# A change to a kernel

A Trainium2 kernel in raw Bass. Each change is traced through the code before it is run; then its result is given, and at the end why.

## The inputs

From the reference program:

~~~python
D_MODEL = 1024
BATCH = 1
SEQ = 1024
DEPTH = 1
CHUNK = 64
Q_BLOCK = 128
MEM_LEN = 256
NORM_EPS = 1e-6
MIX_WIDTH = D_MODEL
MLA_WIDTH = MIX_WIDTH // 2
RWKV_WIDTH = MIX_WIDTH - MLA_WIDTH
MLA_HEADS = 8
MLA_V_DIM = MLA_WIDTH // MLA_HEADS
MLA_NOPE_DIM = MLA_V_DIM
MLA_ROPE_DIM = MLA_NOPE_DIM // 2
MLA_Q_RANK = 3 * D_MODEL // 16
MLA_KV_RANK = D_MODEL // 8
ROPE_THETA = 10000.0
RWKV_HEAD = 64
RWKV_HEADS = RWKV_WIDTH // RWKV_HEAD
DECAY_RANK = 32
ICL_RANK = 32
GATE_RANK = 96
VRES_RANK = 32
GN_EPS = 64e-5
CA_HEADS = 4
CA_HEAD_DIM = D_MODEL // CA_HEADS
D_FF = 4 * D_MODEL
MLA_COLS = MLA_Q_RANK + MLA_KV_RANK + MLA_ROPE_DIM
RWKV_COLS0 = 3 * RWKV_WIDTH + DECAY_RANK + ICL_RANK + GATE_RANK
RWKV_COLS = RWKV_COLS0 + VRES_RANK
IN_COLS0 = MLA_COLS + RWKV_COLS0
IN_COLS = MLA_COLS + RWKV_COLS
kernel_name = "hybrid_mla_rwkv7_stream_encoder"
~~~

The reference program's inputs, by name, type and shape:

~~~text
x: float32 [1, 1024, 1024]
mem: float32 [1, 256, 1024]
positions: int32 [1, 1024]
mix_norm: float32 [1, 1024]
w_in_first: float32 [1024, 2048]
w_in_rest: float32 [0, 1024, 2080]
shift_mu_first: float32 [1696]
shift_mu_rest: float32 [0, 1728]
mla_q_norm: float32 [1, 192]
mla_w_uq: float32 [1, 192, 768]
mla_kv_norm: float32 [1, 128]
mla_w_ukv: float32 [1, 128, 1024]
mla_out_norm: float32 [1, 512]
rwkv_w0: float32 [1, 512]
rwkv_w2: float32 [1, 32, 512]
rwkv_a0: float32 [1, 512]
rwkv_a2: float32 [1, 32, 512]
rwkv_g2: float32 [1, 96, 512]
rwkv_v0: float32 [0, 512]
rwkv_v2: float32 [0, 32, 512]
rwkv_k_k: float32 [1, 512]
rwkv_k_a: float32 [1, 512]
rwkv_r_k: float32 [1, 8, 64]
rwkv_ln_w: float32 [1, 512]
rwkv_ln_b: float32 [1, 512]
w_out: float32 [1, 1024, 1024]
ca_norm: float32 [1, 1024]
mem_norm: float32 [1024]
ca_wq: float32 [1, 1024, 1024]
ca_wkv: float32 [1, 1024, 2048]
ca_wo: float32 [1, 1024, 1024]
mlp_norm: float32 [1, 1024]
mlp_w_up: float32 [1, 1024, 4096]
mlp_w_down: float32 [1, 4096, 1024]
final_norm: float32 [1024]
~~~

## The kernel

This version passes the check below. Parts that the changes do not touch are left out, as marked.

~~~python
from contextlib import ExitStack
import math
import numpy as np
import concourse.bass as bass
from concourse import mybir
F32 = mybir.dt.float32
F32R = mybir.dt.float32r
I32 = mybir.dt.int32
ACT = mybir.ActivationFunctionType
ALU = mybir.AluOpType
AX_X = mybir.AxisListType.X
P = 128
D = 1024
S = 1024
KT = D // P
NW = S // P
HALF = 512
MEM = 256
CH = 64
NC = S // CH
# ... lines 21 to 28 stand in the diff
CA_HEADS = 4
QR, KVR, ROPE = 192, 128, 32
EPS = 1e-6
GN_EPS = 64e-5
EXPM05 = math.exp(-0.5)
MLA_SCALE = (HD + ROPE) ** -0.5
CA_SCALE = 256 ** -0.5
CA_STEPS = 4 * CA_HEADS
MAGIC = 12582912.0
T_CQ, T_CQWA, T_CKV, T_GK, T_R, T_K, T_V = 0, 1, 2, 3, 4, 8, 12
V_MIX, V_CA, V_MLP, V_FIN, V_MEM, V_MU = 0, 8, 16, 24, 32, 40
V_QN, V_KVN, V_ON = 56, 58, 59
V_W0, V_A0, V_KK, V_KA, V_RK, V_LW, V_LB = 63, 67, 71, 75, 79, 83, 87
NV = 91
C_ID, C_MS, C_ML, C_BQ, C_SEL, C_E1, C_E2, C_BO, C_BM, C_RA, C_RB = (
    0, 150, 534, 662, 918, 1174, 1302, 1430, 1558, 1686, 1814)
C_GE, C_ONE, C_INV, C_SGN, C_NH, C_PI2, C_EPS = 128, 129, 130, 131, 132, 148, 149
C_CV = C_SEL + P
NCON = 1942
SPARE = 1280
U_IN, U_OUT, U_Q, U_O, U_MLP, U_MK, U_MV = 0, 16, 24, 32, 40, 104, 112
GEMMS, PARTS, ROWS = 9, 7, 4
P1, P2, P6, P7, P4, P5, P3 = range(PARTS)
SLOT_END = GEMMS * PARTS * ROWS
W_RING, X_RING, PS_BANKS = 6, 8, 6
DIRECT = 5
FILL = 6
PROJ_TILE = [T_CQ, T_CQWA, T_CKV, T_GK] + [t + p for p in range(PAIRS) for t in (T_R, T_K, T_V)]
MIXED = ((0, 0), (1, 5), (2, 6), (3, 7), (4, 2), (5, 4), (6, 3), (7, 1))
V_BANKS = ((7, 2), (3, 4))
V_EARLY, K_EARLY = 3, 4
V_TILES = (0, 1, 2, 4, 7, 3, 5, 6)
def constants():
    c = np.zeros((P, NCON), np.float32)
    i = np.arange(P)
    part, free = i[:, None], i[None, :]
    same = part // CH == free // CH
    row, col = i[:, None] % CH, np.arange(CH)[None, :]
    c[:, C_ID:C_ID + P] = np.eye(P)
    for n in range(3):
        c[:, C_MS + CH * n:C_MS + CH * n + CH] = (row < col) if n == 1 else (row <= col)
    c[:, C_ML:C_ML + CH] = col < row
    for n in range(LEVELS):
        m = BLK << n
        c[:, C_BQ + CH * n:C_BQ + CH * n + CH] = (
            (row // (2 * m) == col // (2 * m)) & (row % (2 * m) < m) & (col % (2 * m) >= m))
    for h in range(2):
        c[:, C_SEL + CH * h:C_SEL + CH * h + CH] = part == col + HD * h
    c[:, C_CV:C_CV + P] = np.eye(P) - same / HD
    r = np.arange(ROPE)
    half = ROPE // 2
    for base in (64, 96):
        c[96 + r, C_E1 + base + r] = 1.0
        c[96 + half + r[:half], C_E2 + base + r[:half]] = -1.0
        c[96 + r[:half], C_E2 + base + half + r[:half]] = 1.0
    c[:, C_BO:C_BO + P] = same
    c[:, C_BM:C_BM + P] = same / HD
    c[:, C_GE] = GN_EPS
    c[:, C_ONE] = 1.0
    c[:, C_EPS] = EPS
    inv = (10000.0 ** (-np.arange(0, ROPE, 2) / ROPE)).astype(np.float32)
# ... lines 90 to 102 left out
def fill_plan():
    plan, left, u, half, owed = {}, 24, FILL, 1, 0
    for h in range(MLA_HEADS):
# ... lines 106 to 119 left out
        self.sem, self.names, self.n = semaphore, names, len(names)
# ... lines 121 to 123 left out
    def at(self, name, turn=0):
        return (turn + 1) * self.n + self.pos[name]
# ... lines 126 to 129 left out
def build(nc, x_t, mem_t, pos, wall, vecs, con_d, headw, wv_d, lora_d, out_t):
    with ExitStack() as ctx:
# ... lines 132 to 144 left out
        proj, hid, sbx, memr = overlay(("proj", [P, 16, S], F32), ("hid", [P, KT, 2, S], F32R),
                                       ("sbx", [P, 16384], F32), ("memr", [P, 16384], F32R))
# ... lines 147 to 163 left out
        PS = ctx.enter_context(nc.psum_tensor("PS", [P, 8, HALF], F32))
# ... lines 165 to 185 left out
        o_places = [hs_[:, 7168:8192], proj[:, T_K, :], proj[:, T_K + 1, :], o_stage[:, :]]
        o_dram = nc.dram_tensor("o_dram", (PAIRS, P, S), F32, kind="Internal").ap()
        def place(n):
            return sa[:, 1024 * n:1024 * n + 1024]
        rAR = [sa[:, 2048 * n:2048 * n + 2048].rearrange("p (w a t) -> p w a t", w=NW, a=2) for n in range(2)]
        rB, rBh, rKh = ([place(b + n) for n in range(2)] for b in (4, 6, 8))
        rT1, rW, rWi, rA, rKK = (place(n) for n in range(10, 15))
        rStep = step[:, :]
        rBV = [proj[:, t, :] for t in (T_CQ, T_CKV, T_V, T_V + 1)]
# ... lines 195 to 218 left out
        def mixed(t):
            return o_places[t] if t < 4 else proj[:, T_R + t - 4, :]
        cQ = sbx[:, 0:8192].rearrange("p (k t) -> p k t", k=KT)
        mem_raw = [place(4), place(6)]
        mem_sq = [place(8), step[:, :]]
# ... lines 224 to 247 left out
        o_stored, o_loaded = sem("o_stored"), sem("o_loaded")
# ... lines 249 to 304 left out
        def bank_at(place):
            return (place + 4) % PS_BANKS
# ... lines 307 to 340 left out
        mx_gained, part_done, part_kept, mh_squared = (
            sem("mx_gained"), sem("part_done"), sem("part_kept"), sem("mh_squared"))
        f_squared, f_added, f_pe, f_act, f_dve = (
            sem("f_squared"), sem("f_added"), sem("f_pe"), sem("f_act"), sem("f_dve"))
        ws, ev = [f"s1_0_{j}" for j in range(ROWS)], []
        for g in range(SLOT_END):
            n, part, j = part_of(g)
            if part == P1:
                ws += [f"s2_{n}_{j}"]
            if part == P2:
                ws += [f"s4_{n}_{j}"]
            if part == P6:
                ws += [f"s3_{n}_{j}"]
            if part == P3 and n < GEMMS - 1:
                ws += [f"s1_{n + 1}_{j}"]
        W_SUM = Steps(sem("w_sum"), ws)
        X_SUM = Steps(sem("x_sum"), [f"t{t}_{n}_{k}" for n in range(GEMMS) if not is_up(n) or n == 1
                                     for t in (3, 2, 4, 1) for k in range(ROWS)])
        for g in range(SLOT_END):
            n, part, j = part_of(g)
            kinds = {P1: ["e"], P2: ["e"], P6: ["e"], P7: ["e", "va", "vb"], P4: ["e"], P5: ["e", "u", "vc"], P3: ["e"]} if not is_up(n) else {P1: [], P2: ["e", "r"], P6: ["e"], P7: ["e"], P4: ["e", "r"], P5: ["u", "e", "r"], P3: ["e", "r"]}
            ev += [f"{x}{part}_{n}_{j}" for x in kinds[part]]
        EV = Steps(sem("part_out"), ev)
        def squared(n, part, j):
            return 16 * (n // 2) + ROWS * {P2: 0, P4: 1, P5: 2, P3: 3}[part] + j + 1
        MP_ACT = Steps(sem("mla_pre_act"), ["sin", "cos", "sq1", "sq2", "sq3", "lkv", "lq", "fkv", "fq", "cqu"])
        MP_DVE = Steps(sem("mla_pre_dve"), ["posf", "ang", "turns", "m1", "r1", "m2", "r2", "clamp", "abs",
                                            "one", "csc", "css", "ckv", "kr1", "kr2", "kr",
                                            "cq0", "cq1"])
        MP_PE = Steps(sem("mla_pre_pe"), ["skv", "sq", "e12"])
        m_pe, m_act, m_dve, m_pool = ["qp0", "kp0", "vp0"], ["k0", "v0"], ["q0"], []
        for h in range(MLA_HEADS):
            p, last = h // 2 - 1, h == MLA_HEADS - 1
            for q in range(NW):
                m_pe += [f"s{h}_{q}"] + [f"t{h}_{q - 1}"] * (q >= 1) + [f"o{h}_{q - 2}"] * (q >= 2)
                m_act += [f"e{h}_{q}"] + [f"t{h}_{q - 1}"] * (q >= 1) + [f"oc{h}_{q // 2 - 1}"] * (q in (3, 5, 7))
                m_dve += [f"m{h}_{q}"]
                if p >= 0 and h % 2:
                    m_pe += [f"sp{p}_0", f"sp{p}_1"] * (q == 0)
                    m_dve += [f"ot{p}_0", f"ot{p}_1"] * (q == 1)
                m_dve += [f"o{h}_{q // 2 - 1}"] * (q in (3, 5, 7))
                if p >= 0 and h % 2 == 0:
                    m_pe += [f"sm{p}"] * (q == 1)
                    m_dve += [f"s2{p}", f"vr{p}"] * (q == 1)
            m_pe += [f"qp{h + 1}"] * (not last) + [f"t{h}_7"] + [f"kp{h + 1}"] * (not last) + [f"o{h}_6", f"o{h}_7"]
            m_pe += [f"vp{h // 2 + 1}"] * (h % 2 == 1 and not last)
            m_act += [f"t{h}_7"] + [f"k{h + 1}"] * (not last) + [f"oc{h}_3"] + [f"v{h // 2 + 1}"] * (h % 2 == 1 and not last)
            m_dve += [f"q{h + 1}"] * (not last) + [f"o{h}_3"]
            m_pool += [f"sq{h // 2}", f"pw{h // 2}"] * (h % 2 == 1)
        p = PAIRS - 1
        m_dve += [f"s2{p}", f"vr{p}", f"ot{p}_0", f"ot{p}_1"]
        m_pe += [f"sm{p}", f"sp{p}_0", f"sp{p}_1"]
        def o_banks(p):
            return (3, 1, 3) if p < PAIRS - 1 else (6, 6, 6)
        M_PE, M_ACT, M_DVE, M_POOL = (Steps(sem("mla_pe"), m_pe), Steps(sem("mla_act"), m_act),
                                      Steps(sem("mla_dve"), m_dve), Steps(sem("mla_pool"), m_pool))
        rp_act, rp_dve = sem("rwkv_set_act"), sem("rwkv_set_dve")
        def each(names):
            return [f"{x}_{n}" for n in range(PAIRS) for x in names]
        P_PE = Steps(sem("prep_pe"), each(["lw0", "lw1", "la0", "la1", "ks0", "ks1", "al0", "al1", "al2", "al3",
                                           "rk0", "rk1"]))
# ... lines 402 to 409 stand in the diff
        O_DVE = Steps(sem("post_dve"), each(["yn", "yb", "out0", "out1"]))
        l_pe, l_act, l_dve, l_pool = ["sc0_0", "sc0_1", "tok0_0", "tok0_1", "akv0_0", "akv0_1"], [], ["sc0_0", "sc0_1"], []
        l_act += [f"{x}0_{w}" for w in range(2) for x in ("ag", "bk", "vz")] + [f"akv0_{w}" for w in range(2)]
        for lv in range(LEVELS):
            for x in ("q", "z"):
                l_pe += [f"{x}{lv}_0_{w}" for w in range(2)]
                l_dve += [f"{x}{lv}_0_{w}" for w in range(2)]
        for p in range(PAIRS):
            for g in range(NW // 2):
                ab = [f"{p}_{2 * g + k}" for k in range(2)]
                more = g < NW // 2 - 1 or p < PAIRS - 1
                nx = [f"{p}_{2 * g + 2 + k}" if g < NW // 2 - 1 else f"{p + 1}_{k}" for k in range(2)]
                for x in ("pg", "ry"):
                    l_act += [f"{x}{v}" for v in ab]
                l_pe += [f"{x}{v}" for x in ("pg", "lo") for v in ab] + [f"{x}{v}" for v in ab for x in ("ry", "mn")]
                l_pool += [f"dg{v}" for v in ab]
                l_dve += [f"mt{p}_{g}"]
                for k in range(4):
                    c = 4 * g + k
                    if c < NC - 1:
                        l_dve += [f"st{p}_{c}"]
                    l_pe += ([f"y{p}_{c}", f"st{p}_{c}"] if k == 0 else
                             [f"st{p}_{c}", f"y{p}_{c}"] if c < NC - 1 else [f"y{p}_{c}"])
                    if more:
                        doubling = [f"{'qz'[k % 2]}{k // 2}_{v}" for v in nx]
                        l_pe += doubling + [f"sc{nx[k]}" if k < 2 else f"tok{nx[k - 2]}"]
                        l_dve += doubling
                    if more and k < 2:
                        l_dve += [f"sc{nx[k]}"]
                    if k == 3:
                        l_act += [f"y{p}_{g}"]
                    if more and k >= 2:
                        l_act += [f"{x}{nx[k - 2]}" for x in ("ag", "bk", "vz")]
                if more:
                    l_pe += [f"akv{v}" for v in nx]
                    l_act += [f"akv{v}" for v in nx]
        L_PE, L_ACT, L_DVE, L_POOL = (Steps(sem("loop_pe"), l_pe), Steps(sem("loop_act"), l_act),
                                      Steps(sem("loop_dve"), l_dve), Steps(sem("loop_pool"), l_pool))
        def following(p, g, k):
            return (p, 2 * g + 2 + k) if g < NW // 2 - 1 else (p + 1, k)
        def places(g, k):
            return range(11 * g + 7 + 2 * k, 11 * g + 9 + 2 * k)
        def place_of(p, s):
            return (p, s) if s < SLOTS else (p + 1, s - SLOTS)
        def beside_heads(h, q):
            i = 9 * (h - BESIDE) + q
            if h < BESIDE:
# ... lines 457 to 463 stand in the diff
                                             + ([f"o{g // 2 - 1}_{g % 2}"] if g >= 2 else [])
                                             + ([f"t{g}"] if g < CA_STEPS else [])])
        C_ACT = Steps(sem("ca_act"), [x for g in range(CA_STEPS) for x in
                                      [f"e{g}"] + ([f"h{g // 2 - 2}"] if g % 2 == 0 and g >= 4 else [])]
                      + [f"h{CA_STEPS // 2 - 2}", f"h{CA_STEPS // 2 - 1}"])
        C_DVE = Steps(sem("ca_dve"), ["m0", "b0"] + [x for g in range(CA_STEPS) for x in
                                                     ([f"c{g - 1}"] if g else []) + [f"r{g}", f"p{g}"]
                                                     + ([f"m{g + 1}", f"b{g + 1}"] if g < CA_STEPS - 1 else [])
]
                      + [f"c{CA_STEPS - 1}"])
        STEPS = (MP_ACT, MP_DVE, MP_PE, M_PE, M_ACT, M_DVE, M_POOL, P_PE, P_ACT, P_DVE, P_POOL, O_PE, O_ACT, O_DVE,
                 L_PE, L_ACT, L_DVE, L_POOL, C_PE, C_ACT, C_DVE, W_SUM, X_SUM, EV)
        block = ctx.enter_context(nc.Block())
        @block.sync
        def _(sp):
            def weights(u0, n):
                with sp.Fori(0, n // 2) as i:
                    for k in range(2):
                        sp.wait_ge(w_split, 2 * i + (u0 + k + 1))
                        sp.dma_start(wraw[:, k, :], wall[bass.ds(2 * i + (u0 + k), 1)].rearrange(
                            "a p n -> (a p) n")).then_inc(raw_loaded[k], 16)
            for kt in range(KT):
                sp.dma_start(H[:, kt, :], x_t[kt]).then_inc(x_loaded[kt], 16)
            sp.dma_start(vec[:, :], vecs).then_inc(vec_loaded, 16)
            sp.dma_start(con[:, 0:NCON], con_d).then_inc(con_loaded, 16)
            weights(U_IN, 4)
            sp.wait_ge(zeros_made, 1)
            for k in (1, 2):
                sp.dma_start(matrices[k], zeros).then_inc(zeros_stored, 16)
            def head_weights(p):
                if p == 0:
                    sp.wait_ge(x_summed, 2)
                else:
                    sp.wait_ge(M_PE.sem, M_PE.at(f"kp{2 * p - 1}", -1))
                sp.dma_start(headw_sb, headw[p]).then_inc(headw_loaded, 16)
                sp.dma_start(wv_sb, wv_d[:, P * p:P * p + P]).then_inc(wv_loaded, 16)
            def weight(u):
                sp.wait_ge(w_split, u + 1)
                sp.dma_start(wraw[:, u % 2, :], wall[u]).then_inc(raw_loaded[u % 2], 16)
            def store_o(p):
                sp.wait_ge(M_DVE.sem, M_DVE.at(f"ot{p}_1", -1))
                sp.dma_start(o_dram[p], o_stage[:, :]).then_inc(o_stored, 16)
            head_weights(0)
            sp.wait_ge(xn_ready, KT)
            sp.dma_start(posi, pos.broadcast_to([P, S])).then_inc(pos_loaded, 16)
            for u in range(4, 11):
                weight(u)
            head_weights(1)
            for u in range(11, 15):
                weight(u)
            head_weights(2)
            store_o(0)
            weight(15)
            store_o(1)
            head_weights(3)
            def lora_first(n):
                if n >= 1:
                    sp.wait_ge(P_PE.sem, P_PE.at(f"la1_{n - 1}", -1))
                else:
                    sp.wait_ge(acc_ready, U_OUT + 2)
                sp.dma_start(lora_wa, lora_d[n, :, 0:2 * P]).then_inc(lora_loaded, 16)
            def lora_gate(m):
                if m >= 2:
                    sp.wait_ge(O_PE.sem, O_PE.at(f"lg1_{m - 2}", -1))
                sp.dma_start(lora_g[m % 2], lora_d[m, :, 2 * P:3 * P]).then_inc(gate_loaded, 16)
            def blocks(n):
                for half in range(2):
                    sp.wait_ge(P_DVE.sem, P_DVE.at(f"al{2 * half + 1}_{n}", -1))
                    for c in range(2):
                        sp.dma_start(chunks_in_dram(0, c)[:, 8 * half:8 * half + 8],
                                     rAL[n % 2][chunk(c), 4 * half:4 * half + 4].rearrange("p w h n -> p (w h) n")
                                     ).then_inc(a_stored, 16)
                sp.wait_ge(a_stored, 64 * (n + 1))
                sp.dma_start(bA, blocks_in_dram(0)).then_inc(a_blocks_loaded, 16)
            def inverse(n):
                if n + 1 < PAIRS:
                    lora_first(n + 1)
                sp.wait_ge(P_DVE.sem, P_DVE.at(f"xt_{n}", -1))
                sp.dma_start(blocks_in_dram(1), bX).then_inc(x_blocks_stored, 16)
                sp.dma_start(blocks_in_dram(2), bXT).then_inc(x_blocks_stored, 16)
                sp.wait_ge(x_blocks_stored, 32 * (n + 1))
                if n >= 2:
                    sp.wait_ge(L_PE.sem, L_PE.at(f"pg{n - 2}_{NW - 1}", -1))
                if n == 0:
                    sp.wait_ge(M_PE.sem, M_PE.at(f"s{MLA_HEADS - 1}_{NW - 1}", -1))
                for half in range(2):
                    for k in range(2):
                        for c in range(2):
                            sp.dma_start(rXX[n % 2][chunk(c), k, 4 * half:4 * half + 4].rearrange("p w h n -> p (w h) n"),
                                         chunks_in_dram(1 + k, c)[:, 8 * half:8 * half + 8]).then_inc(xx_loaded[half], 16)
            lora_first(0)
            lora_gate(0)
            store_o(2)
            blocks(0)
            inverse(0)
            sp.wait_ge(o_stored, 16 * (PAIRS - 1))
            for p in range(PAIRS):
                if p < PAIRS - 1:
                    sp.dma_start(o_places[p], o_dram[p]).then_inc(o_loaded, 16)
                if p < PAIRS - 1:
                    blocks(p + 1)
                    inverse(p + 1)
                if p >= 1:
                    lora_gate(p)
            sp.wait_ge(L_PE.sem, L_PE.at(f"tok2_{NW - 1}", -1))
            for k in range(2):
                sp.dma_start(mem_raw[k].rearrange("p (k t) -> p k t", k=4),
                             mem_t[4 * k:4 * k + 4].rearrange("k p t -> p k t")).then_inc(mem_loaded, 16)
            def value_weight(u):
                sp.dma_start(v_raw[u], wall[U_MV + u]).then_inc(mv_loaded[u], 16)
            def loop_read(name):
                sp.wait_ge(L_PE.sem, L_PE.at(name, -1))
            loop_read(f"q{LEVELS - 1}_2_7")
            loop_read("pg2_7")
            for u in range(4):
                value_weight(u)
            sp.wait_ge(xn_ready, KT + 1)
            value_weight(4)
            loop_read(f"q{LEVELS - 1}_3_7")
            value_weight(5)
            loop_read("pg3_7")
            value_weight(6)
            value_weight(7)
            loop_read("ry3_7")
            weights(U_OUT, 2)
            def key_weight(u):
                sp.dma_start(k_raw[u % 3], wall[U_MK + u]).then_inc(mk_loaded[u % 3], 16)
            sp.wait_ge(mm_pe, 1)
            key_weight(0)
            for u, kt in enumerate(V_TILES):
                if u < V_EARLY:
                    sp.wait_ge(mv_first_rest, u + 1)
                else:
                    sp.wait_ge(mv_rest, u - V_EARLY + 1)
                sp.dma_start(H[:, kt, :], x_t[kt]).then_inc(x_loaded[kt], 16)
            sp.wait_ge(O_DVE.sem, O_DVE.at(f"yn_{PAIRS - 1}", -1))
            key_weight(1)
            sp.wait_ge(xn_ready, KT + 4)
            key_weight(2)
            weights(U_OUT + 2, U_Q - U_OUT - 2)
            for u in (3, 4, 5):
                sp.wait_ge(mk_rest, u - 2)
                key_weight(u)
            weights(U_Q, 2)
            sp.wait_ge(mk_rest, K_EARLY)
            key_weight(6)
            sp.wait_ge(mk_last_rest, 1)
            key_weight(7)
            weights(U_Q + 2, U_O - U_Q - 2)
            def quarter(n, j, part):
                u = U_O + 8 * n + j
                if part == 11:
                    sp.dma_start(w11(n)[j], wall[u][:, first_half]).then_inc(raw_11, 16)
                if part == 12:
                    sp.dma_start(rw_12[j], wall[u][:, second_half]).then_inc(raw_12, 16)
                if part == 2:
                    sp.dma_start(rw_2[j], wall[u + ROWS]).then_inc(raw_2[j], 16)
            sp.wait_ge(acc_ready, U_O - 1 + 3)
            for part in (11, 12, 2):
                for j in range(ROWS):
                    quarter(0, j, part)
            for n in range(GEMMS - 1):
                for j in range(ROWS):
                    sp.wait_ge(mw_rest, slot(n, P7, j) + 1)
                    quarter(n + 1, j, 11)
                for j in range(ROWS):
# ... lines 630 to 641 left out
        def _(pool):
# ... lines 643 to 668 left out
            def prep(n, s):
                i = n % 2
                wt = rW.rearrange("p (c t) -> p c t", c=NC)[:, :, CH - 1:CH].broadcast_to([P, NC, CH])
                if s == 17:
                    pool.wait_ge(P_ACT.sem, P_ACT.at(f"W_{n}", -1))
                    if n >= 2:
                        pool.wait_ge(L_PE.sem, L_PE.at(f"ry{n - 2}_{NW - 1}", -1))
# ... lines 676 to 687 left out
            def value_split(u):
                high, low = v_homes[u]
                pool.wait_ge(mv_loaded[u], 16)
                if u == 0:
                    pool.wait_ge(L_PE.sem, L_PE.at(f"tok2_{NW - 1}", -1))
                if u == 1:
                    pool.wait_ge(xn_ready, KT + 3)
                if u == 2:
                    pool.wait_ge(L_PE.sem, L_PE.at(f"tok3_{NW - 1}", -1))
# ... lines 697 to 734 left out
            pool.wait_ge(L_PE.sem, L_PE.at(f"y{PAIRS - 1}_{NC - 1}", -1))
# ... lines 736 to 768 left out
        def _(pe):
# ... lines 770 to 869 left out
            def halves(k):
                return slice(HALF * k, HALF * k + HALF)
            def m_at(st, name):
                pe.wait_ge(st.sem, st.at(name, -1))
            def query_proj(h):
# ... lines 875 to 882 left out
                for half in range(2):
                    nc.tensor.matmul(PS[:, half, :], headw_sb[:, wq:wq + P], proj[:, T_CQ, halves(half)],
                                     start=True, stop=False)
                nc.tensor.matmul(PS[:, 0, :], headw_sb[0:HD, wq + P:wq + 2 * P], proj[0:HD, T_CQWA, halves(0)],
                                 start=False, stop=True)
                nc.tensor.matmul(PS[:, 1, :], headw_sb[HD:P, wq + P:wq + 2 * P], cq_upper,
                                 start=False, stop=True).then_inc(M_PE.sem, M_PE.one(f"qp{h}"))
            def key_proj(h):
# ... lines 891 to 893 left out
                for half in range(2):
                    last = nc.tensor.matmul(PS[HD * half:HD * half + HD, 2 + half, :], headw_sb[:, wq:wq + HD],
                                            proj[:, T_CKV, halves(half)], start=True, stop=True)
                last.then_inc(M_PE.sem, M_PE.one(f"kp{h}"))
            def value_proj(p):
# ... lines 899 to 904 left out
                last.then_inc(M_PE.sem, M_PE.one(f"vp{p}"))
            def mla_scores(h, q):
# ... lines 907 to 920 left out
                nc.tensor.matmul(PS[:, b + q // 4, P * (q % 4) + HD:P * (q % 4) + P], mask_row[0:1, 0:P],
                                 mask_row[0:1, P + HD:2 * P], start=False, stop=True).then_inc(M_PE.sem, M_PE.one(f"s{h}_{q}"))
            def mla_turn(h, q):
# ... lines 924 to 934 left out
                last.then_inc(M_PE.sem, M_PE.one(f"t{h}_{q}"))
            def mla_values(h, q):
# ... lines 937 to 954 left out
                last.then_inc(M_PE.sem, M_PE.one(f"o{h}_{q}"))
            def pair_squares(p):
# ... lines 957 to 960 left out
                last.then_inc(M_PE.sem, M_PE.one(f"sm{p}"))
            def pair_factors(p, half):
# ... lines 963 to 970 left out
                last.then_inc(M_PE.sem, M_PE.one(f"sp{p}_{half}"))
# ... lines 972 to 975 left out
            def r_at(st, name):
                pe.wait_ge(st.sem, st.at(name, -1))
            def low_rank(weights, rows, t, bank, half):
                return nc.tensor.matmul(PS[:, bank, :], weights, proj[rows, t, halves(half)], start=True, stop=True)
            def block_sums(half, mask, src, bank):
                return nc.tensor.matmul(PS[:, bank, :], con[:, mask:mask + P], src[:, halves(half)], start=True, stop=True)
            def prep(n, s):
                i, wa, sem_ = n % 2, slice(64, P), P_PE.sem
                def one(name):
                    return P_PE.one(f"{name}_{n}")
# ... lines 986 to 1023 left out
                if s == BONUS:
                    r_at(P_DVE, f"rk_{n}")
                    block_sums(0, C_BO, proj[:, T_R + n, :], 7).then_inc(sem_, one("rk0"))
                if s == BONUS + 1:
# ... lines 1028 to 1049 left out
            def scores(p, w):
# ... lines 1051 to 1068 left out
                last.then_inc(L_PE.sem, L_PE.one(f"sc{p}_{w}"))
            def tokens(p, w):
# ... lines 1071 to 1077 left out
                nc.tensor.matmul(PS[:, b, 3 * P:4 * P], proj[:, T_V + p, win(w)], con[:, C_CV:C_CV + P],
                                 start=True, stop=True).then_inc(
                    L_PE.sem, L_PE.one(f"tok{p}_{w}"))
            def a_v(p, w):
# ... lines 1082 to 1087 left out
                last.then_inc(L_PE.sem, L_PE.one(f"akv{p}_{w}"))
            def double_q(lv, p, w):
# ... lines 1090 to 1098 left out
                last.then_inc(L_PE.sem, L_PE.one(f"q{lv}_{p}_{w}"))
            def double_z(lv, p, w):
# ... lines 1101 to 1111 left out
                last.then_inc(L_PE.sem, L_PE.one(f"z{lv}_{p}_{w}"))
            def solve(p, w):
# ... lines 1114 to 1120 left out
                last.then_inc(L_PE.sem, L_PE.one(f"pg{p}_{w}"))
            def local(p, w):
# ... lines 1123 to 1145 left out
                last.then_inc(L_PE.sem, L_PE.one(f"lo{p}_{w}"))
# ... lines 1147 to 1151 left out
            def other_r(p, w):
                r_at(L_PE, f"lo{p}_{w}")
                for h in range(2):
                    last = from_r(p, w, h, 1 - h)
                last.then_inc(L_PE.sem, L_PE.one(f"ry{p}_{w}"))
            def carry(p, w):
# ... lines 1158 to 1171 left out
                last.then_inc(L_PE.sem, L_PE.one(f"mn{p}_{w}"))
            def state(p, c):
# ... lines 1174 to 1182 left out
                last.then_inc(L_PE.sem, L_PE.one(f"st{p}_{c}"))
            def outputs(p, c):
# ... lines 1185 to 1193 left out
                last.then_inc(L_PE.sem, L_PE.one(f"y{p}_{c}"))
# ... lines 1195 to 1214 left out
            def memory_values(u):
# ... lines 1216 to 1224 left out
                for t in range(2):
                    for a, w in ((0, high), (0, low), (1, high)):
                        for half in range(2):
                            last = nc.tensor.matmul(PS[:, V_BANKS[t][half], :], memn(u, a)[:, win(t)], w[:, halves(half)],
# ... lines 1229 to 1247 left out
            for h in range(MLA_HEADS):
                for q in range(NW):
# ... lines 1250 to 1259 left out
                    if q == NW - 1 and h < MLA_HEADS - 1:
# ... lines 1261 to 1265 left out
                if h < MLA_HEADS - 1:
# ... lines 1267 to 1272 left out
                if h % 2 == 1 and h < MLA_HEADS - 1:
# ... lines 1274 to 1380 left out
            def bank_ready(g):
                place = ring_place(g)
                if place < PS_BANKS:
                    c_at(C_ACT, (f"e{CA_STEPS - 2}", f"e{CA_STEPS - 1}", "h6", "h6", "h7", "h7")[place])
                    return
                before = place - PS_BANKS
# ... lines 1387 to 1458 left out
        def _(act):
# ... lines 1460 to 1509 left out
            def m_at(st, name):
                act.wait_ge(st.sem, st.at(name, -1))
            def keys(h):
                m_at(M_PE, f"kp{h}")
                nc.scalar.copy(mK[0:HD, 0:HALF], PS[0:HD, 2, :])
                nc.scalar.copy(mK[0:HD, HALF:S], PS[HD:P, 3, :]).then_inc(M_ACT.sem, M_ACT.one(f"k{h}"))
            def values(p):
                m_at(M_PE, f"vp{p}")
                nc.scalar.copy(mV.rearrange("p w n -> p (w n)"), two(4)).then_inc(M_ACT.sem, M_ACT.one(f"v{p}"))
            def mla_exp(h, q):
                n, hd = P * (q + 1), h % 2
                m_at(M_DVE, f"m{h}_{q}")
                if q >= 2:
                    m_at(M_PE, f"t{h}_{q - 2}")
                elif h >= 1:
                    m_at(M_PE, f"t{h - 1}_{q + 6}")
# ... lines 1526 to 1528 left out
            def turned(h, q):
                m_at(M_PE, f"t{h}_{q}")
                if q >= 2:
                    m_at(M_PE, f"o{h}_{q - 2}")
                elif h >= 1:
                    m_at(M_PE, f"o{h - 1}_{q + 6}")
                nc.scalar.copy(mPT[q % 2][:, 0:P * (q + 1)], two(4)[:, 0:P * (q + 1)]).then_inc(
                    M_ACT.sem, M_ACT.one(f"t{h}_{q}"))
            def keep_other(h, j):
                hd, n = h % 2, 2 * P
                own, other = (slice(HD * k, HD * k + HD) for k in (hd, 1 - hd))
                m_at(M_PE, f"o{h}_{2 * j + 1}")
# ... lines 1541 to 1545 left out
            def halves(k):
                return slice(HALF * k, HALF * k + HALF)
            def r_at(st, name):
                act.wait_ge(st.sem, st.at(name, -1))
            def prep(n, s):
# ... lines 1551 to 1553 left out
                if s in (0, 1):
                    if s == 0 and n >= 1:
                        r_at(P_DVE, f"rk_{n - 1}")
                    r_at(P_PE, f"lw{s}_{n}")
                    nc.scalar.activation(rT1[:, halves(s)], PS[:, 7, :], ACT.Tanh, bias=vech[:, n:n + 1],
                                         scale=0.5).then_inc(sem_, one(f"tw{s}"))
                if s in (2, 3):
                    r_at(P_PE, f"la{s - 2}_{n}")
                    nc.scalar.activation(rA[:, halves(s - 2)], PS[:, 7, :], ACT.Tanh, bias=vech[:, 4 + n:5 + n],
                                         scale=0.5).then_inc(sem_, one(f"ta{s - 2}"))
                if s == 5:
                    r_at(P_DVE, f"kk_{n}")
                    if n >= 2:
                        r_at(L_PE, f"tok{n - 2}_{NW - 1}")
                    nc.scalar.activation(rBh[i], rKK, ACT.Square).then_inc(sem_, one("kksq"))
                if s in (6, 7):
                    r_at(P_PE, f"ks{s - 6}_{n}")
                    if s == 6 and n >= 2:
                        r_at(L_PE, f"tok{n - 2}_{NW - 1}")
                    nc.scalar.activation(rB[i][:, halves(s - 6)], PS[:, 7, :], ACT.Ln).then_inc(sem_, one(f"kl{s - 6}"))
# ... lines 1574 to 1590 left out
                if s == 17:
                    r_at(P_DVE, f"nkk_{n}")
                    if n >= 2:
                        r_at(L_PE, f"tok{n - 2}_{NW - 1}")
# ... lines 1595 to 1597 left out
            def post(m, s):
# ... lines 1599 to 1603 left out
                if s in (6, 7):
                    r_at(O_PE, f"vs{s - 6}_{m}")
                    nc.scalar.activation(rSq[:, halves(s - 6)], PS[:, 6, :], ACT.Ln, bias=con[:, C_GE:C_GE + 1]).then_inc(
# ... lines 1607 to 1610 left out
            def tokens(p, w):
                s = w % 2
                tok = PS[:, s, :].rearrange("p (k h n) -> p k h n", k=4, h=2)
                r_at(L_PE, f"tok{p}_{w}")
                nc.scalar.copy(rAG[s][:, :, 0:HD], tok[:, 0]).then_inc(L_ACT.sem, L_ACT.one(f"ag{p}_{w}"))
                nc.scalar.copy(rBK[s].rearrange("p k (h n) -> p k h n", h=2), tok[:, 1:3]).then_inc(
                    L_ACT.sem, L_ACT.one(f"bk{p}_{w}"))
                nc.scalar.copy(rVZ[s][:, :, HD:P], tok[:, 3]).then_inc(L_ACT.sem, L_ACT.one(f"vz{p}_{w}"))
            def a_v(p, w):
                s = w % 2
                r_at(L_PE, f"akv{p}_{w}")
# ... lines 1622 to 1633 left out
            def mixed_high(i):
                kt, at = MIXED[i]
                if kt == 0:
                    act.wait_ge(o_loaded, 16 * (PAIRS - 1))
# ... lines 1638 to 1679 left out
            def value_out(k):
                t, half = k // 2, k % 2
                act.wait_ge(mv_done, KT)
                nc.scalar.copy(cV[:, t, halves(half)], PS[:, V_BANKS[t][half], :]).then_inc(mv_out, 1)
# ... lines 1684 to 1693 left out
            for h in range(MLA_HEADS):
# ... lines 1695 to 1707 left out
                if h < MLA_HEADS - 1:
                    keys(h + 1)
                keep_other(h, 3)
                if h % 2 == 1 and h < MLA_HEADS - 1:
# ... lines 1712 to 1718 left out
            for p in range(PAIRS):
                for g in range(NW // 2):
                    ab, t = (2 * g, 2 * g + 1), 11 * g
                    more = g < NW // 2 - 1 or p < PAIRS - 1
                    for w in ab:
                        r_at(L_PE, f"pg{p}_{w}")
# ... lines 1725 to 1727 left out
                    for w in ab:
                        r_at(L_PE, f"ry{p}_{w}")
# ... lines 1730 to 1733 left out
                    for k in range(4):
                        first, second = places(g, k)
                        if k == 3:
                            r_at(L_PE, f"y{p}_{4 * g + 3}")
# ... lines 1738 to 1896 left out
        def _(dve):
# ... lines 1898 to 2009 left out
            def m_at(st, name):
                dve.wait_ge(st.sem, st.at(name, -1))
            def queries(h):
                m_at(M_PE, f"qp{h}")
                m(nc.vector.tensor_tensor(mQ, two(0), mCS, ALU.mult), f"q{h}")
            def row_max(h, q):
                m_at(M_PE, f"s{h}_{q}")
# ... lines 2017 to 2020 left out
            def keep_o(h, j):
                hd, n = h % 2, 2 * P
                own = slice(HD * hd, HD * hd + HD)
                m_at(M_PE, f"o{h}_{2 * j + 1}")
# ... lines 2025 to 2027 left out
            def pair_sums(p):
# ... lines 2029 to 2031 left out
                m_at(M_PE, f"sm{p}")
                m(nc.vector.scalar_tensor_tensor(mSq, PS[:, o_banks(p)[0], 0:16], 1.0 / HD, mFac, ALU.mult, ALU.add),
                  f"vr{p}")
            def o_out(p, half):
                m_at(M_PE, f"sp{p}_{half}")
# ... lines 2037 to 2043 left out
            def r_at(st, name):
                dve.wait_ge(st.sem, st.at(name, -1))
            def halves(k):
                return slice(HALF * k, HALF * k + HALF)
            def prep(n, s):
                i = n % 2
                kk_, r_, v_ = proj[:, T_K + n, :], proj[:, T_R + n, :], proj[:, T_V + n, :]
                def r(ins, name):
                    ins.then_inc(P_DVE.sem, P_DVE.one(f"{name}_{n}"))
                def own(name):
                    r_at(P_DVE, f"{name}_{n}")
                if s == 3:
                    if n >= 1:
                        r_at(P_ACT, f"afirst_{n - 1}")
                    r(nc.vector.tensor_scalar(rKK, kk_, vec[:, V_KK + n:V_KK + n + 1], -1.0, ALU.mult, ALU.mult), "kk")
                if s == 3:
                    r_at(P_ACT, f"tw1_{n}")
                    r(nc.vector.tensor_scalar(rT1, rT1, 1.0, None, ALU.add), "t1p")
                if s == 3:
                    own("t1p")
                    if n == 0:
                        dve.wait_ge(step_made, 2)
                    r(nc.vector.tensor_tensor_scan(rWi, rStep, rT1, 0.0, ALU.mult, ALU.add), "L")
                if s == 4:
                    r_at(P_ACT, f"ta1_{n}")
                    r(nc.vector.tensor_scalar(rA, rA, -0.5, -0.5, ALU.mult, ALU.add), "na")
                if s == 4:
                    own("na")
                    r(nc.vector.tensor_scalar(rT1, rA, 1.0, vec[:, V_KA + n:V_KA + n + 1], ALU.add, ALU.mult), "am")
                if s == 5:
                    own("am")
                    r(nc.vector.scalar_tensor_tensor(rT1, rT1, 1.0, kk_, ALU.subtract, ALU.mult, reverse0=True), "k2")
                if s == 14:
                    r_at(P_ACT, f"kf_{n}")
                    r(nc.vector.scalar_tensor_tensor(rKK, rB[i], 1e12, rKK, ALU.min, ALU.mult), "nkk")
                if s == 15:
                    own("nkk")
                    if n >= 2:
                        r_at(L_PE, f"tok{n - 2}_{NW - 1}")
                    r(nc.vector.tensor_tensor(
                        rAR[i][:, :, 0, :].rearrange("p w (c t) -> p w c t", c=2)[:, :, :, 1:CH],
                        rKK.rearrange("p (w c t) -> p w c t", w=NW, c=2)[:, :, :, 1:CH],
                        rW.rearrange("p (w c t) -> p w c t", w=NW, c=2)[:, :, :, 0:CH - 1], ALU.mult), "at")
                if s == 16:
                    r(nc.vector.tensor_tensor(rA, rA, rKK, ALU.mult), "b")
                if s == 16:
                    own("b")
                    r_at(P_ACT, f"Wi_{n}")
                    r(nc.vector.tensor_tensor(rB[i], rA, rWi, ALU.mult), "bt")
                if s == 17:
                    own("k2")
                    r(nc.vector.tensor_tensor(kk_, rT1, rWi, ALU.mult), "kt")
                if 18 <= s < 22:
                    k = s - 18
                    r_at(P_PE, f"al{k}_{n}")
                    if k == 0 and n == 0:
                        m_at(M_DVE, f"ot{PAIRS - 2}_1")
                    if n >= 2:
                        dve.wait_ge(a_stored, 64 * (n - 1))
                    r(nc.vector.tensor_tensor(
                        rAL[i][:, 4 * (k // 2):4 * (k // 2) + 4, k % 2, :], PS[:, 7, 0:256].rearrange("p (a n) -> p a n", a=4),
                        con[:, C_ML:C_ML + CH].rearrange("p (a n) -> p a n", a=1).broadcast_to([P, 4, CH]), ALU.mult),
                        f"al{k}")
                if s == 21:
                    r_at(P_POOL, f"rt_{n}")
                    r(nc.vector.scalar_tensor_tensor(r_, r_, vec[:, V_RK + n:V_RK + n + 1], rT1, ALU.mult, ALU.mult), "rk")
                if s == 24:
                    if n >= 1:
                        dve.wait_ge(x_blocks_stored, 32 * n)
# ... lines 2113 to 2124 stand in the diff
                            own("x1")
                            dve.wait_ge(a_blocks_loaded, 16 * (n + 1))
                        else:
                            own(f"xa{j - 1}")
                        shape = [P, BLK - 1 - j, j + 1]
                        below, part = bX[:, j + 1:BLK, 0:j + 1], bT[:, j + 1:BLK, 0:j + 1]
                        r(nc.vector.tensor_tensor(part, bA[:, j + 1:BLK, j:j + 1].broadcast_to(shape),
# ... lines 2132 to 2140 stand in the diff
                    ins.then_inc(O_DVE.sem, O_DVE.one(f"{name}_{m}"))
                def own(name):
                    r_at(O_DVE, f"{name}_{m}")
                if s == 15:
                    r_at(O_ACT, f"vf_{m}")
                    r(nc.vector.scalar_tensor_tensor(y, y, vec[:, V_LW + m:V_LW + m + 1], rSq, ALU.mult, ALU.mult), "yn")
                if s == 15:
                    own("yn")
                    r(nc.vector.scalar_tensor_tensor(y, y, vec[:, V_LB + m:V_LB + m + 1], rBV[m], ALU.add, ALU.add),
                      "yb")
                if s in (16, 17):
                    k = s - 16
                    if k == 0:
                        own("yb")
                    r_at(O_PE, f"lg{k}_{m}")
                    r(nc.vector.tensor_tensor(y[:, halves(k)], y[:, halves(k)],
                                              PS[:, 0 if k and m == PAIRS - 1 else 6, :], ALU.mult), f"out{k}")
            def masked_scores(p, w):
                s = w % 2
                r_at(L_PE, f"sc{p}_{w}")
                nc.vector.tensor_tensor(rSC[s].rearrange("p h k n -> p h (k n)"), PS[:, 0:2, 0:3 * CH],
                                        con[:, C_MS:C_MS + 3 * CH].rearrange("p (a n) -> p a n", a=1).broadcast_to(
                                            [P, 2, 3 * CH]), ALU.mult).then_inc(L_DVE.sem, L_DVE.one(f"sc{p}_{w}"))
            def beside(p, s):
                p, s = place_of(p, s)
                if p == PAIRS:
                    return
                if p >= 1:
                    post(p - 1, s - POST)
                else:
                    attention_end(s)
                if p < PAIRS - 1:
                    prep(p + 1, s)
                else:
                    memory_step(s)
            def mixed_low(i):
                kt, at = MIXED[i]
                dve.wait_ge(head_ready, KT + i + 1)
                nc.vector.tensor_tensor(xn[:, at, 1, :], mixed(kt), xn[:, at, 0, :].bitcast(F32),
                                        ALU.subtract).then_inc(xn_ready, 1)
            def memory_scale(kt):
                part = mem_raw[kt // 4][:, MEM * (kt % 4):MEM * (kt % 4) + MEM]
                dve.wait_ge(mm_act, 4)
                nc.vector.scalar_tensor_tensor(part, part, vec[:, V_MEM + kt:V_MEM + kt + 1], mem_rs,
                                               ALU.mult, ALU.mult).then_inc(mm_dve, 1)
            def memory_low(k):
                dve.wait_ge(mn_head, k + 1)
                nc.vector.tensor_tensor(mem_tiles[k][:, :, 1, :], mem_raw[k // 2][:, HALF * (k % 2):HALF * (k % 2) + HALF].rearrange(
                    "p (k t) -> p k t", k=2), mem_tiles[k][:, :, 0, :].bitcast(F32), ALU.subtract).then_inc(mn_rest, 1)
            def memory_step(s):
                if s in (4, 5):
                    mixed_low(s - 4)
                if s in (15, 16):
                    for kt in range(4 * (s - 15), 4 * (s - 15) + 4):
                        memory_scale(kt)
                if s == 17:
                    mixed_low(2)
                if s in (26, 27):
                    memory_low(s - 26)
                if s == 28:
# ... lines 2201 to 2216 left out
            for h in range(MLA_HEADS):
# ... lines 2218 to 2231 left out
                if h < MLA_HEADS - 1:
# ... lines 2233 to 2250 left out
            m_at(M_PE, f"o{MLA_HEADS - 1}_{NW - 1}")
# ... lines 2252 to 2257 left out
            def masked_q(lv, p, w):
                s = w % 2
                r_at(L_PE, f"q{lv}_{p}_{w}")
# ... lines 2261 to 2264 left out
            def added_z(lv, p, w):
                s = w % 2
                r_at(L_PE, f"z{lv}_{p}_{w}")
# ... lines 2268 to 2278 left out
            for p in range(PAIRS):
                for g in range(NW // 2):
# ... lines 2281 to 2285 left out
                    r_at(L_PE, f"mn{p}_{ab[1]}")
# ... lines 2287 to 2292 left out
                    for k in range(4):
                        c = 4 * g + k
                        if c < NC - 1:
                            r_at(L_PE, f"st{p}_{c}")
# ... lines 2297 to 2567 left out
def layout(x, mem, positions, mix_norm, w_in_first, w_in_rest, shift_mu_first, shift_mu_rest,
# ... lines 2569 to 2576 left out
    at = mla + 3 * rw
# ... lines 2578 to 2599 left out
    uq = np.asarray(mla_w_uq)[0].reshape(QR, MLA_HEADS, HD + ROPE)
    swap = np.concatenate([np.arange(HD + ROPE), HD + np.arange(ROPE // 2, ROPE), HD + np.arange(ROPE // 2)])
    uq = uq[:, :, swap].transpose(1, 0, 2)
    ukv = np.asarray(mla_w_ukv)[0].reshape(KVR, MLA_HEADS, 2 * HD)
    headw = np.zeros((MLA_HEADS, P, 320), f32)
# ... lines 2605 to 2609 left out
    wv = ukv[:, :, HD:].reshape(KVR, MLA_HEADS * HD)
# ... lines 2611 to 2632 left out
~~~

## The check

Each version is built for the chip and then run in the instruction-level simulator with its race detector on. The run must end, and the outputs must be finite and agree with the reference within bounds. A version can fail by a data race, a semaphore race, a deadlock, NaN or inf, wrong values, a read of memory that it has not written, or a refusal by the build. The simulator fills memory that was never written with NaN and refuses most reads of bytes that still belong to an earlier tile.

## Change 1, to the kernel above

~~~diff
--- before.py
+++ after.py
@@ -21,8 +21,8 @@
 HD = 64
 BLK = 16
 LEVELS = 2
-SUBST = {26: (0, 1, 2, 3), 27: (4, 5, 6, 7), 29: (8,), 30: (9,), 31: (10, 11), 32: (12, 13), 33: (14,)}
-BONUS = 31
+SUBST = {26: (0, 1, 2, 3), 27: (4, 5, 6, 7), 28: (8, 9, 10, 11), 29: (12, 13), 30: (14,)}
+BONUS = 33
 PAD = BLK * (CH + 1)
 MLA_HEADS = 8
 PAIRS = 4
@@ -402,8 +402,7 @@
         P_ACT = Steps(sem("prep_act"), each(["tw0", "tw1", "ta0", "ta1", "kksq", "kl0", "kl1", "W", "kf", "Wi", "wt0", "wt1", "afirst"]))
         P_DVE = Steps(sem("prep_dve"), each(
             ["kk", "t1p", "L", "na", "am", "k2", "nkk", "at", "b", "bt", "kt", "al0", "al1", "al2", "al3", "rk", "x0", "x1"]
-            + [x for place in SUBST for x in ([f"bv{place - BONUS}"] if place in (BONUS, BONUS + 1) else [])
-               + [y for j in SUBST[place] for y in (f"xm{j}", f"xa{j}")]] + ["xt"]))
+            + [y for place in SUBST for j in SUBST[place] for y in (f"xm{j}", f"xa{j}")] + ["xt", "bv0", "bv1"]))
         P_POOL = Steps(sem("prep_pool"), each(["rt", "kh", "bh"]))
         O_PE = Steps(sem("post_pe"), each(["vs0", "vs1", "lg0", "lg1"]))
         O_ACT = Steps(sem("post_act"), each(["ysq", "vl0", "vl1", "vf"]))
@@ -457,7 +456,7 @@
                 return ()
             if i < 9:
                 return ((0,), (1,), (2,), (3, 4), (5, 6), (7, 8, 9), (10, 11), (12, 13, 14), (15, 16, 17))[i]
-            return ((), (18, 19), (20, 21, 22), (24,), (), (26, 27), (29, 30, 31), (32, 33), ())[i - 9]
+            return ((), (18, 19), (20, 21, 22), (24,), (), (26, 27), (28, 29, 30), (33, 34), ())[i - 9]
         mm_act, mm_dve, mm_pe = sem("mem_act"), sem("mem_dve"), sem("mem_pe")
         C_PE = Steps(sem("ca_pe"), ["s0"] + [x for g in range(CA_STEPS + 2) for x in
                                              ([f"s{g + 1}"] if g < CA_STEPS - 1 else [])
@@ -2113,12 +2112,6 @@
                     r(nc.vector.memset(bX, 0.0), "x0")
                     own("x0")
                     r(nc.vector.memset(sc_s[:, 3456:3712:BLK + 1], 1.0), "x1")
-                if s in (BONUS, BONUS + 1):
-                    k = s - BONUS
-                    r_at(P_PE, f"rk{k}_{n}")
-                    if k == 0 and n == 0:
-                        m_at(M_PE, f"qp{MLA_HEADS - 1}")
-                    r(nc.vector.tensor_tensor(rBV[n][:, halves(k)], PS[:, 7, :], v_[:, halves(k)], ALU.mult), f"bv{k}")
                 if s in SUBST:
                     for j in SUBST[s]:
                         if j == 0:
@@ -2132,9 +2125,15 @@
                                                   bX[:, j:j + 1, 0:j + 1].broadcast_to(shape), ALU.mult), f"xm{j}")
                         own(f"xm{j}")
                         r(nc.vector.tensor_tensor(below, below, part, ALU.add), f"xa{j}")
-                if s == 33:
+                if s == max(SUBST):
                     own(f"xa{BLK - 2}")
                     r(nc.vector.tensor_copy(bXT, bX.rearrange("p i n -> p n i")), "xt")
+                if s in (BONUS, BONUS + 1):
+                    k = s - BONUS
+                    r_at(P_PE, f"rk{k}_{n}")
+                    if k == 0 and n == 0:
+                        m_at(M_PE, f"qp{MLA_HEADS - 1}")
+                    r(nc.vector.tensor_tensor(rBV[n][:, halves(k)], PS[:, 7, :], v_[:, halves(k)], ALU.mult), f"bv{k}")
             def post(m, s):
                 y = proj[:, T_R + m, :]
                 def r(ins, name):
~~~

### Trace

1. The hunks.
 - Constants: `SUBST` moves from 26, 27, 29–33 to 26–30 (8–11 at 28, 12 and 13 at 29, 14 at 30). `BONUS` goes 31 → 33.
 - `P_DVE` names: `bv0`, `bv1` move behind `xt`.
 - `beside_heads`: now (28, 29, 30) then (33, 34).
 - The `bv` block (bank 7, `rBV`, `v_`) moves below `xt`.
 - `xt` (`bXT`, released to sync) moves from step 33 to `max(SUBST)` = 30.

2. Name order against issue order. Step 24 gives x0, x1; 26 gives xm0..xa3; 27 up to xa7; 28 up to xa11; 29 up to xa13; 30 gives xm14, xa14, and in the same call `xt`; then 33 bv0 and 34 bv1. All 15 values of j occur once, and the list reads the same. The counts match.

3. Does the moved bonus keep its waits? `r_at(P_PE, f"rk{k}_{n}")` and, for n = 0, `qp7` travel with it. PE at `BONUS` waits for `rk_n`, which follows al3 in `P_DVE`, so bank 7 is free of al3 before rk0. PE's wait inside `BONUS + 1` is left out. `y` overwrites T_R+n only in pass n; steps 33 and 34 of prep(n) lie in pass n-1 (or beside the heads), and PE matmuls complete in order, as the Trainium skill states in its TensorE page. That closes the read of T_R+n.

4. Do 33 and 34 in one head place (h = 7, q = 7) make a cycle? If PE's rk1 waits for bv0, both engines must reach the place without the other's later work. DVE's `o7_2` also falls at q = 7 and waits for PE's o7_5. The call positions are left out, so this stays open and carries little weight.

5. Who uses `xt`? Sync in `inverse(n)`: `sp.wait_ge(P_DVE.sem, P_DVE.at(f"xt_{n}", -1))`, two stores, `x_blocks_stored` ≥ 32(n+1), then for n ≥ 2 `pg{n-2}_7`, then the `rXX` loads. WAR on `bX`/`bXT` is held by x0's wait for `x_blocks_stored` 32n, and on `rXX` by pg. Those two buffers are safe.

6. What does sync issue after `inverse(n)`? Sync's loop over p: p = 0 loads `o_places[0]`, then `blocks(1)`, `inverse(1)`; the gate load is skipped at p = 0. Then p = 1 begins at once with `sp.dma_start(o_places[p], o_dram[p])`, with no wait before it. `o_places[1]` is `proj[:, T_K, :]`. Who else holds T_K? In prep(0), `kk_ = proj[:, T_K + n, :]` receives `kt` at step 17: pair 0's scaled keys, consumed in pass 0. The body of `scores` is left out, but the score products need kt, and no other printed copy of kt is made for them.

7. When does pair 0 last read it? In `l_pe`, `sc{nx[k]}` sits at k = 0, 1, with nx = windows 2g+2 and 2g+3. Window 7 comes at g = 2, k = 1. So PE's sc0_7 belongs to g = 2, k = 1 of pass 0, and DVE's mask `sc0_7` to the same k.

8. When does xt_1 come? `places(g, k)` is `range(11 * g + 7 + 2 * k, 11 * g + 9 + 2 * k)`; for g = 2, k = 0 it is 29, 30; k = 1 is 31, 32. prep(1) runs beside pass 0. Before the change xt was at 33, after k = 1, so DVE had already passed `r_at(L_PE, "sc0_7")` in `masked_scores`: that ordered xt_1, hence the load of T_K, behind PE's last score read. Now xt_1 is at 30, in k = 0, before DVE waits for sc0_7.

9. Does another wait close the gap? DVE's k = 0 waits reach st0_8, the doubling steps at that k and sc0_6; PE issues sc0_7 later than all of these. On sync after xt_1 only `x_blocks_stored` ≥ 64 stands; for n = 1 neither the pg wait nor the n == 0 wait applies. `lora_first(2)` waits for la1_1, which is earlier; `o_stored` is earlier too. So nothing puts the DMA write of T_K behind sc0_7. The DMA's own latency is no ordering.

10. The next trip: p = 2 loads `o_places[2]` = T_K+1 after `inverse(2)`, which waits for xt_2 (pass 1, step 30) and pg0_7. Pair 1's sc1_7 is again at g = 2, k = 1 of pass 1, so the same gap opens.

11. Weighing. The name order, bank 7 and the block buffers hold. The early `xt` removes the implicit order that kept the reload of `o_places[1]` and `o_places[2]` behind the last score reads of kt. The happens-before gap exists on every schedule, while a cycle at q = 7 is only possible. The forecast is a data race between a sync DMA write of T_K and PE's reads in sc0_7.

Verdict before the run: it fails with a data race (chance of passing: 10 in 100).

### Result

The version failed with a data race.

~~~text
RaceCondition: Single-core race (core 0)
WRITE(proj) without proper synchronization with prior op READ(proj) which is PE instruction #2297, but this WRITE is only synchronized with PE instructions through #2275. The current op is SDMA packets on HWDGE queue of SP (qSPDynamicHW) engines 0,1,2,3,4,5,6,7,8,9,10,11,12,13,14,15 (#75 on engine 0).
Prior Instruction I-4605 :  PE Matmult out=[dt.float32@PS_set+64:[[4096, 64], [1, 128]]] in=[dt.float32@sa_set+1792:[[16384, 64], [128, 2], [1, 64]], dt.float32@proj_set+9088:[[16384, 64], [1, 64]]] start_tensor_calc=True stop_tensor_calc=True tile_size=(64, 64) tile_position=(0, 0) 
Current Instruction I-184 :  SP DMACopy out=[dt.float32@proj_set+8192:[[16384, 128], [1, 1024]]] in=[dt.float32@o_dram_set+131072:[[1024, 128], [1, 1024]]] queue=qSPDynamicHW mode=Copy oob_is_err=True cce_op=AluOpType.bypass single_packet=False ant_dge_precooked=True  update:S[o_loaded]+=16
~~~

## Trying a fix

Steps 8 and 9 found it. The write I-184 is sync's load of `o_places[1]`: offset 8192 is `T_K`. PE read #2297 starts at 9088, window 7 of that tile, so it belongs to `sc0_7`; sync is ordered only through #2275. Step 10's `sc1_7` needs the same wait.

~~~diff
--- before.py
+++ after.py
@@ -558,4 +558,6 @@
             sp.wait_ge(o_stored, 16 * (PAIRS - 1))
             for p in range(PAIRS):
+                if 1 <= p < PAIRS - 1:
+                    sp.wait_ge(L_PE.sem, L_PE.at(f"sc{p - 1}_{NW - 1}", -1))
                 if p < PAIRS - 1:
                     sp.dma_start(o_places[p], o_dram[p]).then_inc(o_loaded, 16)
~~~

Each load of `T_K` and `T_K + 1` now follows the last score read of its pair, and `xt` keeps its early step. No semaphore count changes. A cycle is unlikely: `inverse(p)` is already issued before the wait, and what sync issues next serves later windows. The remaining risk is another order that the late `xt` or early `bv` supplied, at a line left out, such as the next use of bank 7. Chance of passing: 84 in 100.

The patched version passed the check.

The run confirms that the two added waits let the kernel pass; the patched version was not run on a chip. The patch cures the fault: each reload waits for the last score read of the pair that used the tile, and the early `xt` stays. It gives up no printed overlap, since `blocks(p + 1)` for p ≥ 1 waits for steps of the next pass anyway. By the printed orders the load could also stand after `inverse(p + 1)`, with no wait added: `xt` of pair p + 1 comes in pass p, after DVE's wait for window 7 of pair p - 1. That form was not run.

## Why change 1 failed

The rule, from the message: a write into a reused tile needs a chain of waits from the earlier read by another engine. Before the change that chain ran through DVE, which reached step 33 only after its wait in `masked_scores`, so sync inherited the order from `xt`. A chip is exposed too: no printed wait holds the DMA back behind that read, and by the Trainium skill's DMA page the DMA engines do not wait on semaphores, so only a wait on the issuing sequencer can hold the load back.

The trace in hindsight. Steps 6 to 9 decided it, and they hold: the unguarded load, the last score read at g = 2, k = 1, and `xt_1` moved from 33 to 30. The message confirms the tile, the window and the engines.

Step 6 inferred, with the body of `scores` left out, that PE reads `kt` in `proj`; the printed matmul operands bear that out. Step 8 assumed that each place is called at its k, whose call lines are left out.

Step 4's doubt about a cycle at 33 and 34 is settled for the simulator: the patched version keeps those places and ends. Step 10's second gap was not reported by itself, since the first race stopped the version; the patched version closes it with the wait for `sc1_7`.

To carry over. When a step that another queue waits for moves earlier, list every later instruction on that queue, and check which earlier reads and writes of the same bytes only the old position had ordered ahead of it; a wait of its own helps only if it covers them.
